# A change to a kernel

A Trainium2 kernel in raw Bass. Each change is traced through the code before it is run; then its result is given, and at the end why.

## The inputs

From the reference program:

~~~python
D_MODEL = 1024
BATCH = 1
SEQ = 512
DEPTH = 1
N_MEM = 256
D_MIX = D_MODEL
D_HYENA = D_MIX // 2
HYENA_GROUPS = 8
HYENA_ORDER = 2
D_MLSTM = D_MIX - D_HYENA
MLSTM_HEADS = 4
MLSTM_HEAD_DIM = D_MLSTM // MLSTM_HEADS
MLSTM_CHUNK = 64
FILTER_BANDS = 16
FILTER_EMB = 1 + 2 * FILTER_BANDS
FILTER_HIDDEN = 64
FILTER_DIRS = 2
FILTER_CH = HYENA_ORDER * FILTER_DIRS * D_HYENA
FILTER_OUT_SCALE = 0.05
DECAY_TARGET = 1e-2
SHORT_DECAY_PCT = 0.3
LONG_DECAY_PCT = 1.5
XATTN_HEADS = 4
XATTN_HEAD_DIM = D_MODEL // XATTN_HEADS
D_FF = 4 * D_MODEL
EPS = 1e-6
HY_COLS = (HYENA_ORDER + 1) * D_HYENA
ML_QK_COLS = 2 * D_MLSTM
ML_GATE_COLS = 4 * MLSTM_HEADS
D_IN_PROJ = HY_COLS + ML_QK_COLS + 2 * D_MLSTM + ML_GATE_COLS
DEPTH_2 = 2
CONV_WIDTH = 512
CONV_K = 3
SWA_HEADS = 8
SWA_KV_HEADS = 2
SWA_HEAD_DIM = 64
WINDOW = 128
SWA_BLOCK = 128
GLA_HEADS = 4
GLA_DK = 64
GLA_DV = 128
GLA_GATE_RANK = 16
GLA_GATE_TAU = 16.0
GLA_CHUNK = 64
MLA_HEADS = 4
MLA_Q_RANK = 256
MLA_NOPE = 64
def setup_inputs(seed=0):
    out = dict(first_inputs(seed))
    for name, value in second_inputs(seed + 1).items():
        if name != "x":
            out[name + "_2"] = value
    return out
def setup_inputs(seed=0):
    import zlib
    import numpy as np
    out = dict(_drawn_inputs(seed))
    spreads = {}
    factors = {'hy_filt_freq1': 8.0,
     'hy_filt_freq2': 8.0,
     'hy_norm_g': 4.785,
     'ml_conv_b': 5.215,
     'ml_norm_g': 4.918,
     'norm_x_g': 8.0,
     'norm_mem_g': 8.0,
     'norm_ff_g': 3.277,
     'ev_sinks_2': 8.0,
     'od_gla_b_gate_2': 7.186,
     'od_gla_norm_g_2': 8.0,
     'od_mla_q_norm_g_2': 8.0,
     'od_mla_kv_norm_g_2': 8.0}
    for name, (base, spread) in spreads.items():
        noise = np.random.default_rng([zlib.crc32(name.encode()), seed]).standard_normal(out[name].shape)
        drawn = base * np.exp(spread * noise) if base else spread * noise
        out[name] = jnp.asarray(drawn.astype(out[name].dtype))
    for name, factor in factors.items():
        out[name] = (out[name] * factor).astype(out[name].dtype)
    return out
~~~

## The kernel

This version passes the check below. Parts that the changes do not touch are left out, as marked.

~~~python
import math
from contextlib import ExitStack
import numpy as _np
import concourse.bass as bass
from concourse import mybir
P = 128
T = 512
D = 1024
KT = D // P
HALF = T // 2
HALVES = slice(0, HALF), slice(HALF, T)
N_MEM = 256
# ... lines 13 to 18 left out
GLU_GROUPS = 11
# ... lines 20 to 23 left out
N_PANELS = 15 + 4 + 16 + 2 * FF_GROUPS + 9 + 4 + 3 * GLU_GROUPS + 9 + 4 + 3 * GLU_GROUPS
# ... lines 25 to 37 left out
CONST = {}
N_CONST = 0
for _name, _n in CONST_LIST:
    CONST[_name] = (N_CONST, _n)
    N_CONST += _n
# ... lines 43 to 49 stand in the diff
ALU = mybir.AluOpType
ACT = mybir.ActivationFunctionType
AX = mybir.AxisListType.X
class Ring:
    def __init__(self, banks, done, free):
        self.banks, self.done, self.free, self.n, self.at = banks, done, free, 0, {}
    def take(self, key):
        assert key not in self.at, key
        self.at[key] = self.n
# ... lines 59 to 73 left out
def build(nc, x_in, mem_in, weights, params, small_w, const, dft, y_out):
    with ExitStack() as ctx:
# ... lines 76 to 78 left out
        def sem(name):
            if name not in sems:
                sems[name] = ctx.enter_context(nc.semaphore(name))
            return sems[name]
# ... lines 83 to 85 left out
        A = Ring(psum_a, sem("a_done"), [sem(f"a_free{i}") for i in range(4)])
        B = Ring(psum_b, sem("b_done"), [sem(f"b_free{i}") for i in range(3)])
        G = Ring(psum_b + [psum_den], sem("g_done"), [sem(f"g_free{i}") for i in range(4)])
        X = sb("X", KT, T)
# ... lines 90 to 108 left out
        ARENA = sb("ARENA", ARENA_N)
        def par(name, j=0, p=P):
            return PAR[0:p, PARAM[name][0] + j:PARAM[name][0] + j + 1]
# ... lines 112 to 176 left out
        NT = Arena(8192).take(8, T)
# ... lines 178 to 187 left out
        GLU_BLOCKS = block_parts(m.take(7 * BLOCK))
        GLU_SUMS = m.take(3 * BLOCK)
        GLU_V = four(ARENA[:, 7168:11264])
# ... lines 191 to 199 left out
        IN_ARENA, IN_MIX, IN_LAST, IN_LOW = (2, 3), (4, 5), 6, (7, 8)
# ... lines 201 to 245 left out
        panel_of = {}
# ... lines 247 to 258 left out
        def groups(b, heads, n):
# ... lines 260 to 286 left out
        FF = Mlp("ff", FF_GROUPS, False, "ff", "final", FF16, FF_BLOCKS, FF_SUMS, FF_V, IN_ARENA, 0)
        GLU0 = Mlp("glu0", GLU_GROUPS, True, "ln_mix0", "ln_ffn0", GLU16, GLU_BLOCKS, GLU_SUMS, GLU_V, IN_LOW, len(FF.pairs))
        GLU1 = Mlp("glu1", GLU_GROUPS, True, "ln_mix1", "ln_ffn1", GLU16, GLU_BLOCKS, GLU_SUMS, GLU_V, IN_LOW, len(FF.pairs) + len(GLU0.pairs))
        tiles_before = {"ff": 0, "glu0": 2 * FF_GROUPS, "glu1": 2 * FF_GROUPS + 2 * GLU_GROUPS}
        MLPS = {M.norm: n for n, M in enumerate((FF, GLU0, GLU1))}
        sums_before = lambda M, n: 3 * (M.seven[M.pairs[0][1]] + n)
        def seven_done(eng, n, name):
            eng.wait_ge(sem("seven_done"), 7 * n + PRODUCTS.index(name) + 1)
        NORMS = ("mix", "mem", "x", "ff", "final", "ln_mix0", "ln_ffn0", "ln_mix1", "ln_ffn1")
        NORMS_LN = NORMS[5:]
# ... lines 297 to 314 left out
        def _(pe):
# ... lines 316 to 395 left out
            def project(name, tiles, rhs, first_wait=None, head=None, homes=None, tail=None, middle=None, first=0):
# ... lines 397 to 441 left out
            def norm_sum(name, half):
# ... lines 443 to 445 left out
                for kt in range(0, KT, step):
                    if name in PAIRED:
                        pe.wait_ge(sem("pair_summed"), 4 * (2 * PAIRED.index(name) + half) + kt // 2 + 1)
# ... lines 449 to 452 left out
            def mean_sum(name, half):
                bank = reuse(B, ("mean", name, half))
                pe.wait_ge(sem("x_summed"), 2 * NORMS_LN.index(name) + half + 1)
# ... lines 456 to 764 left out
            def mlp(M):
                G16 = M.hidden
                half_panels([(M.name,) + key for key in M.head],
                            [lambda m, half, key=key: (M.name,) + key + (m, half) for key in M.head], M.homes, U16,
                            wait=low_halves(M.norm), **second_sums(M.norm))
                even, odd, first, second = slice(0, KT, 2), slice(1, KT, 2), *HALVES
                source = {"q1": (A11, lambda l: U16[:, l, even, first]), "q5": (S1, lambda l: V16[:, l, V5]),
                          "q2": (A12, lambda l: U16[:, l, odd, first]), "q6": (S2, lambda l: V16[:, l, V6]),
                          "q3": (S4, lambda l: U16[:, l, odd, second]), "q7": (S3, lambda l: V16[:, l, V7]),
                          "q4": (A22, lambda l: V16[:, l, V4])}
# ... lines 775 to 782 left out
                def first_five(key):
                    n, g = M.seven[key], len(released)
                    panel_of[(M.name,) + key] = g
                    home_of.append(IN_BLOCKS)
                    earlier.append(None)
                    released.append((sem("seven_done"), 7 * n + 7))
                    pe.wait_ge(sem("blocks_low"), 2 * n + 1)
                    if n:
# ... lines 791 to 811 stand in the diff
                before = None
                for plain, seven in M.pairs:
                    w, g = panel()
                    panel_of[(M.name,) + plain] = g
                    w = w.rearrange("p l (k c) -> p l k c", k=KT)
                    for m in range(2):
                        bank = reuse(A, (M.name,) + plain + (m,))
                        for kt in range(KT):
                            last = product(bank[:, :], lambda l: w[:, l, kt, m * P:(m + 1) * P], lambda l: U16[:, l, kt, :], kt == 0, kt == KT - 1)
                            if before and m == 0 and kt == KT // 2 - 1:
                                sixth(before)
                        last.then_inc(A.done, 1)
                        if before and m == 0:
                            seventh(before)
                    released[g] = A.done, A.n
                    first_five(seven)
                    before = seven
                kept = {}
                steps_done = [0]
                def weights(key, tiles):
                    if key not in kept:
                        w, g = panel(IN_LAST if key == M.down_panels[-1] else None)
                        panel_of[M.name, key] = g
# ... lines 835 to 841 left out
                for n, (key, tiles) in enumerate(M.low_steps):
                    w, g = weights(key, tiles)
                    final = n == len(M.low_steps) - 1
                    for m in range(4):
# ... lines 846 to 854 left out
                        if n == 0 and m == 0:
                            sixth(before)
                        elif n == 0 and m == 1:
                            seventh(before)
                    if not final:
                        step_done(g, last)
                    elif key != "both":
                        released[g] = A.done, A.n
                pe.wait_ge(sem("tile_21"), M.seven[before] + 1)
                pe.wait_ge(sem("tile_added"), 3 * M.seven[before] + 3)
# ... lines 865 to 877 left out
                end = len(M.high_steps) - 2
                for n in range(end):
# ... lines 880 to 883 left out
                for n in (end, end + 1):
                    for m in range(4):
                        last = part(n, m, 0)
                        if n > end and m % 2:
                            last.then_inc(A.done, 1)
                for m in range(4):
                    part(end, m, 1)
                    last = part(end + 1, m, 1)
# ... lines 892 to 894 left out
                for n in (end, end + 1):
                    released[weights(*M.high_steps[n])[1]] = A.done, A.n
            mlp(FF)
# ... lines 898 to 1089 left out
            mlp(GLU1)
# ... lines 1091 to 1096 left out
        BIAS = {"ln_mix0": "mix_b0", "ln_ffn0": "ffn_b0", "ln_mix1": "mix_b1", "ln_ffn1": "ffn_b1"}
# ... lines 1098 to 1100 left out
        in_nt = lambda kt, half: NT[:, kt, HALVES[half]]
        in_x = lambda kt, half: X[:, kt, HALVES[half]]
        in_mem = lambda kt, half: MEM[:, kt, :]
        @block.scalar
        def _(act):
# ... lines 1106 to 1125 left out
            def split(g):
                act.wait_ge(landed[g % 2], 16 * (g // 2 + 1))
                if earlier[g] is not None:
                    act.wait_ge(*released[earlier[g]])
                nc.scalar.activation(HOMES[home_of[g]][:, 0, :], W[g % 2][:, :], ACT.Copy, scale=W_SCALE).then_inc(sem("panel_high"), 1)
            def used(name, n=0):
                split(panel_of[name] + n + 2)
            def raw_high(M, key):
                n, g = M.seven[key], panel_of[(M.name,) + key]
# ... lines 1135 to 1139 left out
            def sums_high(M, key):
                act.wait_ge(sem("block_sum"), 4 * M.seven[key] + 3)
                nc.scalar.activation(M.blocks[:, 0, S1:S4 + 1].rearrange("p b k c -> p (b k c)"), M.sums, ACT.Copy, scale=W_SCALE)\
                    .then_inc(sem("blocks_high"), 1)
            def rest_high(M, key):
                n, g = M.seven[key], panel_of[(M.name,) + key]
                if n:
                    seven_done(act, n - 1, "q4")
# ... lines 1148 to 1155 stand in the diff
                seven_done(act, M.seven[key], ("q1", "q5", "q6")[i])
                bank = psum_b[(0, 2, 0)[i]]
                nc.scalar.activation(PART[i], bank[:, 0:HALF], ACT.Copy, scale=-DESCALE if i == 1 else DESCALE).then_inc(sem("part_read"), 1)
            def high(ready, n, out, src, signal, bias=None):
                act.wait_ge(ready, n)
# ... lines 1161 to 1164 left out
            def high_tile(name, half, kt, src, parts16):
                high(sem(f"gained_{name}"), 8 * half + kt + 1, parts16[:, 0, kt, HALVES[half]], src(kt, half), f"high_{name}")
            def norm(name, src, out, parts16, meanwhile):
# ... lines 1168 to 1191 left out
            def row_copies(R, b):
                for n, grp in enumerate(R.trans(b)):
# ... lines 1194 to 1201 left out
                    elif R is SWA and b:
                        last = nc.scalar.activation(PTE[:, 2 * h0:2 * h0 + 4, cols], whole, ACT.Copy)
                    elif R is SWA:
# ... lines 1205 to 1219 left out
            def first_tiles(M, j, half=None):
                cols, ext = (slice(0, T), ()) if half is None else (HALVES[half], (half,))
                for m in range(2):
                    key = (M.name, M.ups[0], j, m) + ext
                    when_done(act, A, key)
                    nc.scalar.activation(TS[:, 2 * (j % 2) + m, cols], A.bank(key)[:, 0:cols.stop - cols.start],
                                         ACT.Silu if M.gated else ACT.Relu, scale=DESCALE).then_inc(A.freed_sem(key), 1)
            def hidden_high(M, j, ms=(0, 1)):
                for m in ms:
                    if M.gated and j == 0:
                        when_free(act, A, (M.name, "up", 0, m, 1))
                    elif M.gated:
                        act.wait_ge(sem("gated_tile"), 2 * (M.seven["up", j] - len(FF.pairs)) + m + 1)
                        if m:
                            act.wait_ge(sem("tile_21"), M.seven["up", j] + 1)
                    else:
                        act.wait_ge(sem("relu_squared"), 2 * j + m + 1)
                    nc.scalar.activation(M.hidden[:, 0, 2 * j + m, :], GF[:, 2 * (j % 2) + m, :], ACT.Copy).then_inc(sem("hidden_high"), 1)
            def plain_tile(M, key, m):
                j = key[1]
                tile = (M.name,) + key + (m,)
                when_done(act, A, tile)
                nc.scalar.activation(TS[:, 2 * (j % 2) + m, :], A.bank(tile)[:, :], ACT.Silu if M.gated else ACT.Relu, scale=DESCALE)\
                    .then_inc(A.freed_sem(tile), 1)
            def tile_21(M, key):
                seven_done(act, M.seven[key], "q4")
                nc.scalar.activation(TS[:, 3, HALVES[0]], psum_b[0][:, 0:HALF], ACT.Copy, scale=-DESCALE).then_inc(sem("tile_21"), 1)
            def used_panels(M, keys):
                for key in keys:
                    split(panel_of[M.name, key] + 2)
            def mlp(M):
                if not M.gated:
                    first_tiles(M, 1, 0)
# ... lines 1253 to 1261 stand in the diff
                    sums_high(M, seven)
                    if before:
# ... lines 1264 to 1277 stand in the diff
                split(panel_of[(M.name,) + before] + 2)
                hidden_high(M, before[1], (0,))
                if not M.gated:
                    tile_21(M, before)
                hidden_high(M, before[1], (1,))
                used_panels(M, M.down_panels[:-3])
                act.wait_ge(sem("hidden_low"), tiles_before[M.name] + 2 * M.groups)
                used_panels(M, M.down_panels[-3:-2])
                if M.next_norm in HEAD:
                    for n in range(2):
                        split(head_panel(M.next_norm, n))
            def layer_norm(name, meanwhile=None):
                n = NORMS_LN.index(name)
                root_table()
                for half in range(2):
# ... lines 1293 to 1296 left out
                    for kt in range(KT):
                        x, bias = in_x(kt, half), par(BIAS[name], kt)
                        if name == "ln_ffn1":
                            high(sem(f"gained_{name}"), 8 * half + kt + 1, U[:, kt, HALVES[half]], x, "y_ready", bias)
                        elif kt % 2 == 0:
                            high(sem(f"gained_{name}"), 8 * half + kt + 1, U16[:, 0, kt, HALVES[half]], x, f"high_{name}", bias)
                        else:
                            act.wait_ge(sem(f"gained_{name}"), 8 * half + kt + 1)
                            nc.scalar.activation(U16[:, 0, kt, HALVES[half]], x, ACT.Identity, bias=bias)
                            nc.scalar.activation(x, x, ACT.Identity, bias=bias).then_inc(sem(f"high_{name}"), 1)
# ... lines 1307 to 1312 left out
            split(0)
            for kt in range(KT):
                high_tile("mix", 0, kt, in_qk, U16)
            split(1)
# ... lines 1317 to 1323 left out
            split(2)
# ... lines 1325 to 1330 left out
            def centre_tap(j):
                when_done(act, A, ("in", j))
                nc.scalar.activation(conv_tile(j), A.bank(("in", j))[:, :], ACT.Identity, bias=par("conv_b", j),
                                     scale=par("conv_w1", j)).then_inc(sem("centre_tap"), 1)
# ... lines 1335 to 1342 left out
            split(3)
# ... lines 1344 to 1376 left out
            for h in range(4):
# ... lines 1378 to 1388 left out
                for k, n in enumerate((3, 3, 2)):
# ... lines 1390 to 1392 left out
                    for d in range(2):
                        first, end = max(3 * k, 4 * d), min(3 * k + n, 4 * d + 4)
# ... lines 1395 to 1470 left out
            def high_tiles(name, parts16, tiles):
                for key, j, cols, q in tiles:
                    when_done(act, A, key)
                    nc.scalar.activation(parts16(0, j)[:, cols], A.bank(key)[:, 0:cols.stop - cols.start], ACT.Copy, scale=DESCALE)\
                        .then_inc(sem(f"high_{name}"), 1)
# ... lines 1476 to 1523 left out
            def output_high(name, tiles, first):
                for j in range(tiles):
                    when_done(act, A, (name, j))
                    nc.scalar.activation(MIX16[:, 0, first + j, :], A.bank((name, j))[:, :], ACT.Copy).then_inc(sem(f"high_{name}"), 1)
# ... lines 1528 to 1686 left out
            for n in range(2):
                split(head_panel("ln_mix1", n))
            layer_norm("ln_mix1", lambda: first_tiles(GLU1, 0, 0))
            mlp(GLU1)
            layer_norm("ln_ffn1")
        @block.vector
        def _(dve):
# ... lines 1694 to 1701 left out
            def split(g):
                home = HOMES[home_of[g]]
                dve.wait_ge(sem("panel_high"), g + 1)
                nc.vector.scalar_tensor_tensor(out=home[:, 1, :], in0=W[g % 2][:, :], scalar=W_SCALE, in1=home[:, 0, :],
                                               op0=ALU.mult, op1=ALU.subtract).then_inc(sem("panel_low"), 1)
            def block_sums(M, key):
                n, g = M.seven[key], panel_of[(M.name,) + key]
                block = lambda i: W[g % 2][:, i * BLOCK:(i + 1) * BLOCK]
                s1, s2, s4 = (M.sums[:, i * BLOCK:(i + 1) * BLOCK] for i in range(3))
                dve.wait_ge(landed[g % 2], 16 * (g // 2 + 1))
                nc.vector.tensor_tensor(s1, block(3), block(2), ALU.add).then_inc(sem("block_sum"), 1)
                dve.wait_ge(sem("block_sum"), 4 * n + 1)
                nc.vector.tensor_tensor(s2, s1, block(0), ALU.add).then_inc(sem("block_sum"), 1)
                dve.wait_ge(sem("block_sum"), 4 * n + 2)
                nc.vector.tensor_tensor(s4, s2, block(1), ALU.add).then_inc(sem("block_sum"), 1)
                nc.vector.tensor_tensor(block(3), block(3), block(0), ALU.add).then_inc(sem("block_sum"), 1)
            def block_low(M, first, end, src, high, n, signal):
                flat = lambda l: M.blocks[:, l, first:end].rearrange("p b k c -> p (b k c)")
                dve.wait_ge(sem(high), n)
                nc.vector.scalar_tensor_tensor(out=flat(1), in0=src, scalar=W_SCALE, in1=flat(0), op0=ALU.mult, op1=ALU.subtract)\
                    .then_inc(sem(signal), 1)
            def raw_low(M, key):
                n, g = M.seven[key], panel_of[(M.name,) + key]
                block_low(M, A11, A12 + 1, W[g % 2][:, 0:2 * BLOCK], "blocks_high", 2 * n + 1, "blocks_low")
            def sums_low(M, key):
                n = M.seven[key]
                block_low(M, S1, S4 + 1, M.sums, "blocks_high", 2 * n + 2, "blocks_low")
# ... lines 1729 to 1759 stand in the diff
                n, j = M.seven[key], key[1]
                dest = GF if M.gated else TS
                m, half = ((0, 0), (0, 1), (1, 1))[i]
                seven_done(dve, n, ("q2", "q3", "q7")[i])
                dve.wait_ge(sem("part_read"), 3 * n + (1, 3, 2)[i])
                if M.gated and j >= 2 and i != 1:
# ... lines 1766 to 1769 left out
            def finish(M, key, m):
                n, j = M.seven[key], key[1]
                at = 2 * (j % 2) + m
                if M.gated:
                    plain = (M.name, "gate", j, m)
                    when_free(dve, A, plain)
# ... lines 1776 to 1778 left out
                    else:
                        dve.wait_ge(sem("tile_added"), 3 * n + 3)
                        second = HALVES[1]
                        nc.vector.tensor_tensor(GF[:, at, second], GF[:, at, second], TS[:, at, second], ALU.mult).then_inc(sem("gated_tile"), 1)
# ... lines 1783 to 1785 left out
                else:
# ... lines 1787 to 1792 left out
                    nc.vector.scalar_tensor_tensor(out=GF[:, at, :], in0=TS[:, at, :], scalar=0.0, in1=TS[:, at, :], op0=ALU.max, op1=ALU.mult)\
                        .then_inc(sem("relu_squared"), 1)
            def used(name, n=0):
                split(panel_of[name] + n + 2)
# ... lines 1797 to 1799 left out
            def low(ready, n, out, src, high_part, signal):
                dve.wait_ge(sem(ready), n)
                nc.vector.tensor_tensor(out, src, high_part, ALU.subtract).then_inc(sem(signal), 1)
            def gain_tiles(name, half, src, out, gain, late={}):
                here = name in BIAS and name != "ln_ffn1"
                for kt in range(KT):
                    nc.vector.scalar_tensor_tensor(out=out(kt, half), in0=src(kt, half), scalar=par(gain, kt), in1=RINV[:, HALVES[half]],
                                                   op0=ALU.mult, op1=ALU.mult).then_inc(sem(f"gained_{name}"), 1)
                    if here and kt % 2:
                        x = out(kt - 1, half)
                        dve.wait_ge(sem(f"high_{name}"), 8 * half + kt)
                        nc.vector.scalar_tensor_tensor(out=U16[:, 1, kt - 1, HALVES[half]], in0=x, scalar=par(BIAS[name], kt - 1),
                                                       in1=U16[:, 0, kt - 1, HALVES[half]], op0=ALU.add, op1=ALU.subtract)\
# ... lines 1813 to 1816 left out
            def norm(name, src, out, gain):
                first, second = arrivals(name)
                at = sum_tile(name) + 1
                if SUMMED[name] in (FF, GLU0, GLU1):
                    at //= 2
                for add in first:
                    add()
                for half in range(2):
                    if name in NORMS_LN:
                        centre(name, half)
                    if half == 0:
                        for add in second[:at]:
                            add()
                    inverse(name, half)
                    assert half or len(late_at[name]) == len(second) - at
                    late = dict(zip(late_at[name], second[at:])) if half == 0 else {}
                    gain_tiles(name, half, src, out, gain, late)
            def arrivals(name):
                lists = [], []
                source = SUMMED[name]
                if source in (FF, GLU0, GLU1):
# ... lines 1838 to 1840 left out
                else:
                    for key, kt, cols, q in tile_list[source]:
                        def add(key=key, kt=kt, cols=cols, q=q):
# ... lines 1844 to 1846 left out
                            elif q == 0:
# ... lines 1848 to 1853 left out
            def centre(name, half):
# ... lines 1855 to 1859 left out
                for kt in range(KT):
                    nc.vector.tensor_tensor(X[:, kt, cols], X[:, kt, cols], MU[:, cols], ALU.subtract).then_inc(sem("centred"), 1)
            def output_low(name, tiles, first):
                for j in range(tiles):
                    key = (name, j)
                    dve.wait_ge(sem(f"high_{name}"), j + 1)
# ... lines 1866 to 1870 left out
            def low_tiles(name, parts16, tiles):
                for n, (key, j, cols, q) in enumerate(tiles):
                    dve.wait_ge(sem(f"high_{name}"), n + 1)
                    nc.vector.scalar_tensor_tensor(out=parts16(1, j)[:, cols], in0=A.bank(key)[:, 0:cols.stop - cols.start], scalar=DESCALE,
                                                   in1=parts16(0, j)[:, cols], op0=ALU.mult, op1=ALU.subtract).then_inc(A.freed_sem(key), 1)
                    if q is not None:
                        used(name, q)
            def add_tile(key, kt, cols):
                when_done(dve, A, key)
                nc.vector.scalar_tensor_tensor(out=X[:, kt, cols], in0=A.bank(key)[:, 0:cols.stop - cols.start], scalar=DESCALE,
                                               in1=X[:, kt, cols], op0=ALU.mult, op1=ALU.add).then_inc(A.freed_sem(key), 1)
            def add_pair(key, kt, cols):
                when_done(dve, A, key)
                x = X[:, kt:kt + 2, cols]
                nc.vector.scalar_tensor_tensor(out=x, in0=A.bank(key)[:, :].rearrange("p (a t) -> p a t", a=2), scalar=DESCALE,
                                               in1=x, op0=ALU.mult, op1=ALU.add).then_inc(A.freed_sem(key), 1)
            def row_max(R, b):
# ... lines 1888 to 1909 left out
                if R is SWA:
                    link(nc.vector.tensor_tensor(st[:, 0, :], st[:, 0, :], PAR[:, PARAM["sinks"][0]:PARAM["sinks"][0] + 8], ALU.max))
                    nc.vector.tensor_tensor(st[:, 3, :], PAR[:, PARAM["sinks"][0]:PARAM["sinks"][0] + 8], st[:, 0, :], ALU.subtract)
# ... lines 1913 to 1931 left out
            def used_panels(M, keys):
                for key in keys:
                    split(panel_of[M.name, key] + 2)
            def mlp(M, scaled=None):
                def hidden(j, half=None):
                    cols, ext = (slice(0, T), ()) if half is None else (HALVES[half], (half,))
                    n = cols.stop - cols.start
                    for m in range(2):
                        g = GF[:, 2 * (j % 2) + m, cols]
                        ts = TS[:, 2 * (j % 2) + m, cols]
                        up = (M.name, "up", j, m) + ext
                        if M.gated:
                            when_free(dve, A, (M.name, "gate", j, m) + ext)
                            when_done(dve, A, up)
                        else:
                            when_free(dve, A, up if half is None else up[:-1] + (1,))
                        if j >= 2:
                            dve.wait_ge(sem("hidden_low"), tiles_before[M.name] + 2 * (j - 2) + m + 1)
                        if M.gated:
                            nc.vector.scalar_tensor_tensor(out=g, in0=A.bank(up)[:, 0:n], scalar=DESCALE, in1=ts,
                                                           op0=ALU.mult, op1=ALU.mult).then_inc(A.freed_sem(up), 1)
                        else:
                            ins = nc.vector.tensor_tensor(g, ts, ts, ALU.mult)
                            if half != 0:
                                ins.then_inc(sem("relu_squared"), 1)
# ... lines 1957 to 1984 stand in the diff
                    if n + 1 < len(M.pairs):
                        block_sums(M, M.pairs[n + 1][1])
                    before = seven
                add_part(M, before, 1)
                finish(M, before, 0)
                split(panel_of[(M.name,) + before] + 2)
                add_part(M, before, 2)
                finish(M, before, 1)
# ... lines 1993 to 1999 left out
                if M.next_norm in HEAD:
                    for n in range(2):
                        split(head_panel(M.next_norm, n))
            def layer_norm(name):
                norm(name, in_x, in_x, GAIN[name])
# ... lines 2005 to 2007 left out
            for half in range(2):
                inverse("mix", half)
                gain_tiles("mix", half, in_x, in_qk, "norm_mix")
                if half == 0:
                    split(0)
# ... lines 2013 to 2015 left out
                if half == 0:
                    split(1)
            split(2)
            dve.wait_ge(sem("taps_scaled"), 1)
            taps_no = {j: n for n, j in enumerate((*range(12, 20), *range(12)))}
            def conv(j):
# ... lines 2022 to 2024 left out
                link(nc.vector.scalar_tensor_tensor(out=y[:, 1:T], in0=bank[:, 0:T - 1], scalar=par("conv_w0", j), in1=y[:, 1:T],
                                                    op0=ALU.mult, op1=ALU.add))
                nc.vector.scalar_tensor_tensor(out=y[:, 0:T - 1], in0=bank[:, 1:T], scalar=par("conv_w2", j), in1=y[:, 0:T - 1],
# ... lines 2028 to 2031 left out
            split(3)
            for n, bias in ((0, "gate_bi"), (1, "gate_bf")):
                when_done(dve, A, "gate")
                at = slice(64 * n, 64 * n + 64)
                nc.vector.tensor_scalar(ROWS[0:64, n, :], A.bank("gate")[at, :], DESCALE, par(bias, p=P)[at, :], ALU.mult, ALU.add)\
# ... lines 2037 to 2044 left out
            link(nc.vector.scalar_tensor_tensor(out=ROWS[0:64, 3, :], in0=ROWS[0:64, 1, :], scalar=0.0, in1=ROWS[0:64, 2, :],
                                                op0=ALU.min, op1=ALU.subtract))
# ... lines 2047 to 2051 left out
            link(nc.vector.tensor_tensor(ROWS[0:64, 0, :], ROWS[0:64, 0, :], ROWS[0:64, 4, :], ALU.subtract))
# ... lines 2053 to 2066 left out
            def sine_arg(n):
# ... lines 2068 to 2070 left out
                nc.vector.tensor_scalar(arg, B.bank(key)[0:64, :], par(f"filt_b{n + 1}", p=64), par(f"filt_f{n + 1}", p=64), ALU.add, ALU.mult)\
# ... lines 2072 to 2085 left out
            def decay_arg(h, n):
# ... lines 2087 to 2090 left out
                nc.vector.tensor_scalar(EXPW[:, d, spans[d](j)], A.bank(key)[:, spans[d](j)], AS[:, j, 32 * d + h:32 * d + h + 1], 0.0,
                                        ALU.subtract, ALU.max).then_inc(sem("decay_arg") if j < 3 else A.freed_sem(key), 1)
# ... lines 2093 to 2120 left out
            def taps(o, tt):
# ... lines 2122 to 2125 left out
                nc.vector.tensor_tensor(HD[:, tt, :], f, b, ALU.subtract).then_inc(sem("taps"), 1)
# ... lines 2127 to 2171 left out
            def ml_low(heads):
                for h in heads:
                    key = ("rn", "ml", h)
                    dve.wait_ge(sem("ml_high"), h + 1)
                    nc.vector.scalar_tensor_tensor(out=MIX16[:, 1, 4 + h, :], in0=B.bank(key)[:, :], scalar=par("ml_norm", h),
                                                   in1=MIX16[:, 0, 4 + h, :], op0=ALU.mult, op1=ALU.subtract).then_inc(B.freed_sem(key), 1)
            def butterflies(what, o, kt, middle=None):
                for part in range(2):
# ... lines 2180 to 2186 left out
                    even, odd = (what, o, kt, part, 0), (what, o, kt, part, 1)
# ... lines 2188 to 2191 left out
                    nc.vector.tensor_tensor(plus, e, A.bank(odd)[:, :], ALU.add).then_inc(A.freed_sem(odd), 1)
            def multiply(o, kt):
                when_free(dve, A, ("spec", o, kt, 1, 1))
                for sign in range(2):
# ... lines 2196 to 2207 left out
                    nc.vector.tensor_tensor(YC[tile], PR[0], PR[1], ALU.subtract).then_inc(sem("product"), 1)
# ... lines 2209 to 2252 left out
            first, second = arrivals("x")
# ... lines 2254 to 2264 left out
            def km_low(q):
                for j in (2 * q, 2 * q + 1):
                    dve.wait_ge(sem("high_km"), j + 1)
                    nc.vector.scalar_tensor_tensor(out=KM16[:, 1, j, :], in0=A.bank(("km", j))[:, 0:N_MEM], scalar=DESCALE,
                                                   in1=KM16[:, 0, j, :], op0=ALU.mult, op1=ALU.subtract).then_inc(A.freed_sem(("km", j)), 1)
            def qx_low(q):
                for j in (2 * q, 2 * q + 1):
                    dve.wait_ge(sem("high_qx"), j + 1)
                    nc.vector.scalar_tensor_tensor(out=QX16[:, 1, j, :], in0=A.bank(("qx", j))[:, :], scalar=DESCALE,
                                                   in1=QX16[:, 0, j, :], op0=ALU.mult, op1=ALU.subtract).then_inc(A.freed_sem(("qx", j)), 1)
# ... lines 2275 to 2327 left out
            def eq_low(q):
                for j in (2 * q, 2 * q + 1):
                    dve.wait_ge(sem("high_eq"), j + 1)
                    nc.vector.scalar_tensor_tensor(out=QE16[:, 1, j, :], in0=A.bank(("eq", j))[:, :], scalar=DESCALE,
                                                   in1=QE16[:, 0, j, :], op0=ALU.mult, op1=ALU.subtract).then_inc(A.freed_sem(("eq", j)), 1)
# ... lines 2333 to 2380 left out
            for t in range(2):
                key = ("gg", t)
                when_done(dve, A, key)
                nc.vector.tensor_scalar(LG[:, t, :], A.bank(key)[:, :], par("gla_b", t), None, ALU.add).then_inc(A.freed_sem(key), 1)
# ... lines 2385 to 2446 left out
            nc.vector.scalar_tensor_tensor(out=CQN[:, 0, :], in0=CQ[:, 0, :], scalar=par("q_norm", 0), in1=A.bank(("lat", 0))[:, :],
                                           op0=ALU.mult, op1=ALU.mult)
            scale_rows(("lat", 0), CQN[:, 1, :], CQ[:, 1, :], par("q_norm", 1))
            scale_rows(("lat", 1), CQN[:, 2, :], CKV[:, 0, :], par("kv_norm"))
# ... lines 2451 to 2481 left out
            for h in range(4):
                scale_rows(("rn", "gla", h), OGL[:, h, :], OGL[:, h, :], par("gla_norm"))
# ... lines 2484 to 2490 left out
            mlp(GLU1, 64)
            layer_norm("ln_ffn1")
        @block.gpsimd
        def _(pool):
# ... lines 2495 to 2507 left out
            def norm_low(name, src, parts16, halves=None):
                for half in (range(n_pieces(name)) if halves is None else halves):
                    for kt in range(KT):
                        pool.wait_ge(sem(f"high_{name}"), 8 * half + kt + 1)
                        out, high_part = parts16[:, 1, kt, HALVES[half]], parts16[:, 0, kt, HALVES[half]]
                        nc.gpsimd.tensor_tensor(out, src(kt, half), high_part, ALU.subtract).then_inc(sem(f"low_{name}"), 1)
# ... lines 2514 to 2530 left out
                nc.gpsimd.tensor_tensor(HT(tt), HT(tt), OG[:, tt, :].rearrange("p (a b) -> p a b", a=4), ALU.mult).then_inc(sem("ml_gated"), 1)
            for o in range(2):
                if o == 0:
                    when_free(pool, B, ("rn", "ml", 3))
                    pool.dma_start(IDFT[:, :, :, :], dft[:, 2048:4096].rearrange("p (a b c) -> p a b c", a=2, b=2)).then_inc(sem("idft_landed"), 16)
# ... lines 2536 to 2544 stand in the diff
            def odd_low(name):
                for half in range(2):
                    for kt in range(1, KT, 2):
                        pool.wait_ge(sem(f"high_{name}"), 8 * half + kt + 1)
                        nc.gpsimd.tensor_tensor(U16[:, 1, kt, HALVES[half]], in_x(kt, half), U16[:, 0, kt, HALVES[half]], ALU.subtract)\
                            .then_inc(sem(f"low_{name}"), 1)
            def rescale(name):
                if name in MLPS:
                    pool.wait_ge(sem("v_made"), 4 * MLPS[name] + 4)
                for n in range(2 * KT):
                    kt, half = n % KT, n // KT
                    x = in_x(kt, half)
                    if name not in NORMS_LN:
                        pool.wait_ge(sem(f"low_{name}"), n + 1)
                    elif kt % 2:
# ... lines 2560 to 2562 left out
                    if name in NORMS_LN and kt % 2 == 0:
                        nc.gpsimd.tensor_scalar(x, x, par(BIAS[name], kt), ALPHA, ALU.add, ALU.mult).then_inc(sem("scaled"), 1)
# ... lines 2565 to 2579 left out
                            link(ins)
                        else:
                            ins.then_inc(sem("x_summed"), 1)
            def layer_norm(name):
                sum_x(name, 0)
# ... lines 2585 to 2590 stand in the diff
                sum_pairs("final", half)
# ... lines 2592 to 2598 stand in the diff
            pool.memset(AT[64:P, 0:2560], 0.0).then_inc(sem("at_zeroed"), 1)
            pool.wait_ge(sem("at_zeroed"), 1)
            pool.wait_ge(sem("kr_ready"), 1)
            for h in range(4):
                nc.gpsimd.tensor_copy(KML[64:96, h, :], KR[64:96, 0, :]).then_inc(sem("mla_kr_ready"), 1)
            for h in range(4):
                when_free(pool, A, ("rn", "gla", h))
# ... lines 2606 to 2612 stand in the diff
            def load(g, i=None):
                if i is not None:
                    sp.wait_ge(sem("panel_low"), i * 2 + (g - 1))
                elif g >= 2:
                    sp.wait_ge(sem("panel_low"), g - 1)
                src = weights[g] if i is None else weights[i * 2 + g]
                sp.dma_start(W[g % 2][:, :], src).then_inc(landed[g % 2], 16)
            for n in range(4):
                sp.dma_start(X[:, 2 * n:2 * n + 2, HALVES[0]], x_in[:, 2 * n:2 * n + 2, HALVES[0]]).then_inc(sem(f"x_landed0_{n}"), 16)
            sp.wait_ge(sem("x_landed0_1"), 16)
            load(0)
            sp.dma_start(X[:, :, HALVES[1]], x_in[:, :, HALVES[1]]).then_inc(sem("x_landed1"), 16)
            load(1)
            pairs = (N_PANELS - 2) // 2
            with sp.Fori(0, pairs) as i:
                load(2, i)
                load(3, i)
            for g in range(2 + 2 * pairs, N_PANELS):
# ... lines 2631 to 2659 left out
def _seven_from(panels, first):
    return [_by_blocks(w) if n >= first and n % 2 else w for n, w in enumerate(panels)]
def _swiglu_panels(gate, up, down):
    return _seven_from([w for pair in zip(_panels_k8(gate), _panels_k8(up)) for w in pair], 3) + _down_panels(down)
def _weight_stream(a):
# ... lines 2665 to 2686 left out
    gq, gk, gv, glow, gr, cq, ckv, kr = _np.split(od, _np.cumsum([256, 256, 512, 16, 512, 256, 128]), axis=1)
# ... lines 2688 to 2727 left out
        at = 64 if f else 0
# ... lines 2729 to 2806 left out
~~~

## The check

Each version is built for the chip and then run in the instruction-level simulator with its race detector on. The run must end, and the outputs must be finite and agree with the reference within bounds. A version can fail by a data race, a semaphore race, a deadlock, NaN or inf, wrong values, a read of memory that it has not written, or a refusal by the build. The simulator fills memory that was never written with NaN and refuses most reads of bytes that still belong to an earlier tile.

## Change 1, to the kernel above

~~~diff
--- before.py
+++ after.py
@@ -43,7 +43,7 @@
 SMALL_W1, SMALL_W2, SMALL_W3, SMALL_GATE, N_SMALL = 0, 64, 128, 2176, 2432
 BLOCK = 512
 A11, A12, S1, S2, S4, A22, S3 = range(7)
-V5, V6, V4, V7 = range(4)
+V5, V6, V7, V4 = range(4)
 PRODUCTS = ("q1", "q5", "q2", "q6", "q3", "q7", "q4")
 F32 = mybir.dt.float32
 F16 = mybir.dt.float16
@@ -791,21 +791,24 @@
                         pe.wait_ge(sem("tile_21"), n)
                     one_of_seven("q1")
                     pe.wait_ge(sem("blocks_low"), 2 * n + 2)
-                    pe.wait_ge(sem("v_low"), 4 * MLPS[M.norm] + 4)
+                    pe.wait_ge(sem("v_low"), 4 * MLPS[M.norm] + 1)
                     if n:
                         pe.wait_ge(sem("tile_added"), 3 * n - 1)
                     one_of_seven("q5")
                     one_of_seven("q2")
                     pe.wait_ge(sem("part_read"), 3 * n + 1)
+                    pe.wait_ge(sem("v_low"), 4 * MLPS[M.norm] + 2)
                     one_of_seven("q6")
                     pe.wait_ge(sem("part_read"), 3 * n + 2)
                     one_of_seven("q3")
                 def sixth(key):
                     pe.wait_ge(sem("panel_low"), panel_of[(M.name,) + key] + 1)
                     pe.wait_ge(sem("part_read"), 3 * M.seven[key] + 3)
+                    pe.wait_ge(sem("v_low"), 4 * MLPS[M.norm] + 3)
                     one_of_seven("q7")
                 def seventh(key):
                     pe.wait_ge(sem("tile_added"), 3 * M.seven[key] + 3)
+                    pe.wait_ge(sem("v_low"), 4 * MLPS[M.norm] + 4)
                     one_of_seven("q4")
                 for key in [("mean", M.norm, 1), ("sum", M.norm, 0), ("sum", M.norm, 1)][0 if M.gated else 1:]:
                     pe.wait_ge(B.freed_sem(key), B.freed_at(key))
@@ -1148,8 +1151,8 @@
                 act.wait_ge(sem("block_sum"), 4 * n + 4)
                 nc.scalar.activation(M.blocks[:, 0, A22:S3 + 1].rearrange("p b k c -> p (b k c)"), W[g % 2][:, 2 * BLOCK:4 * BLOCK], ACT.Copy, scale=W_SCALE)\
                     .then_inc(sem("panel_high"), 1)
-            def v_high(M):
-                for v in (V5, V6, V4, V7):
+            def v_high(M, vs):
+                for v in vs:
                     act.wait_ge(sem("v_made"), 4 * MLPS[M.norm] + v + 1)
                     nc.scalar.activation(V16[:, 0, v], M.v32[:, v], ACT.Copy, scale=-1.0 if v == V7 else 1.0).then_inc(sem("v_high"), 1)
             def read_part(M, key, i):
@@ -1253,9 +1256,7 @@
                 split(head_panel(M.norm, 2))
                 for j in range(1 if M.gated else 2):
                     first_tiles(M, j, 1)
-                v_high(M)
-                for j in range(1 if M.gated else 2):
-                    hidden_high(M, j)
+                v_high(M, (V5, V6))
                 before = None
                 for plain, seven in M.pairs:
                     raw_high(M, seven)
@@ -1264,14 +1265,23 @@
                         hidden_high(M, before[1], (0,))
                         if not M.gated:
                             tile_21(M, before)
-                    plain_tile(M, plain, 0)
-                    rest_high(M, seven)
-                    if before:
+                        plain_tile(M, plain, 0)
+                        rest_high(M, seven)
                         hidden_high(M, before[1], (1,))
-                    split(panel_of[(M.name,) + seven] + 1)
-                    plain_tile(M, plain, 1)
-                    for i in range(3):
-                        read_part(M, seven, i)
+                        split(panel_of[(M.name,) + seven] + 1)
+                        plain_tile(M, plain, 1)
+                        for i in range(3):
+                            read_part(M, seven, i)
+                    else:
+                        rest_high(M, seven)
+                        plain_tile(M, plain, 0)
+                        split(panel_of[(M.name,) + seven] + 1)
+                        plain_tile(M, plain, 1)
+                        for i in range(3):
+                            read_part(M, seven, i)
+                        v_high(M, (V7, V4))
+                        for j in range(1 if M.gated else 2):
+                            hidden_high(M, j)
                     if not M.gated:
                         hidden_high(M, plain[1])
                     before = seven
@@ -1729,31 +1739,34 @@
             def rest_low(M, key):
                 g = panel_of[(M.name,) + key]
                 block_low(M, A22, S3 + 1, W[g % 2][:, 2 * BLOCK:4 * BLOCK], "panel_high", g + 1, "panel_low")
-            def v_made(M, src):
+            def v_made(M, src, v):
                 at = 4 * MLPS[M.norm]
                 even, odd, first, second = slice(0, KT, 2), slice(1, KT, 2), *HALVES
-                v5, v6, v4, v7 = (M.v32[:, v] for v in range(4))
-                dve.wait_ge(sem(f"high_{M.norm}"), 16)
-                dve.wait_ge(sem(f"gained_{M.norm}"), 16)
-                nc.vector.tensor_tensor(v5, src[:, even, first], src[:, even, second], ALU.subtract).then_inc(sem("v_made"), 1)
-                dve.wait_ge(sem("v_made"), at + 1)
-                nc.vector.scalar_tensor_tensor(out=v6, in0=v5, scalar=-1.0, in1=src[:, odd, second], op0=ALU.mult, op1=ALU.subtract)\
-                    .then_inc(sem("v_made"), 1)
-                dve.wait_ge(sem("v_made"), at + 2)
-                nc.vector.scalar_tensor_tensor(out=v4, in0=v6, scalar=-1.0, in1=src[:, odd, first], op0=ALU.mult, op1=ALU.subtract)\
-                    .then_inc(sem("v_made"), 1)
-                if M.norm in BIAS:
+                out = M.v32[:, v]
+                if v == V5:
+                    dve.wait_ge(sem(f"high_{M.norm}"), 16)
+                    dve.wait_ge(sem(f"gained_{M.norm}"), 16)
+                    last = nc.vector.tensor_tensor(out, src[:, even, first], src[:, even, second], ALU.subtract)
+                elif v == V6:
+                    dve.wait_ge(sem("v_made"), at + V5 + 1)
+                    last = nc.vector.scalar_tensor_tensor(out=out, in0=M.v32[:, V5], scalar=-1.0, in1=src[:, odd, second],
+                                                          op0=ALU.mult, op1=ALU.subtract)
+                elif v == V4:
+                    dve.wait_ge(sem("v_made"), at + V6 + 1)
+                    last = nc.vector.scalar_tensor_tensor(out=out, in0=M.v32[:, V6], scalar=-1.0, in1=src[:, odd, first],
+                                                          op0=ALU.mult, op1=ALU.subtract)
+                elif M.norm in BIAS:
                     for i in range(4):
-                        last = nc.vector.scalar_tensor_tensor(out=v7[:, i, :], in0=src[:, 2 * i, second], scalar=par(BIAS[M.norm], 2 * i),
+                        last = nc.vector.scalar_tensor_tensor(out=out[:, i, :], in0=src[:, 2 * i, second], scalar=par(BIAS[M.norm], 2 * i),
                                                               in1=src[:, 2 * i + 1, second], op0=ALU.add, op1=ALU.subtract)
                 else:
-                    last = nc.vector.tensor_tensor(v7, src[:, even, second], src[:, odd, second], ALU.subtract)
+                    last = nc.vector.tensor_tensor(out, src[:, even, second], src[:, odd, second], ALU.subtract)
                 last.then_inc(sem("v_made"), 1)
-            def v_low(M):
-                at = 4 * MLPS[M.norm]
-                for v in (V5, V6, V4, V7):
-                    dve.wait_ge(sem("v_high"), at + v + 1)
-                    dve.wait_ge(sem("v_made"), at + v + 1)
+            def v_low(M, vs):
+                at = 4 * MLPS[M.norm] + 1
+                for v in vs:
+                    dve.wait_ge(sem("v_high"), at + v)
+                    dve.wait_ge(sem("v_made"), at + v)
                     nc.vector.scalar_tensor_tensor(out=V16[:, 1, v], in0=M.v32[:, v], scalar=-1.0 if v == V7 else 1.0, in1=V16[:, 0, v],
                                                    op0=ALU.mult, op1=ALU.subtract).then_inc(sem("v_low"), 1)
             def add_part(M, key, i):
@@ -1957,28 +1970,36 @@
                 if M.gated:
                     hidden(0, 0)
                 split(head_panel(M.norm, 2))
-                v_made(M, X if M.gated else NT)
+                src = X if M.gated else NT
+                v_made(M, src, V5)
+                v_made(M, src, V6)
                 if M.gated:
                     hidden(0, 1)
-                else:
-                    for j in range(2):
-                        for half in range(2):
-                            hidden(j, half)
-                v_low(M)
-                block_sums(M, M.pairs[0][1])
+                v_low(M, (V5, V6))
                 before = None
                 for n, (plain, seven) in enumerate(M.pairs):
                     if before:
                         add_part(M, before, 1)
-                    raw_low(M, seven)
-                    if before:
+                        raw_low(M, seven)
                         finish(M, before, 0)
-                    sums_low(M, seven)
-                    if before:
                         add_part(M, before, 2)
+                        sums_low(M, seven)
                         finish(M, before, 1)
-                    rest_low(M, seven)
-                    split(panel_of[(M.name,) + seven] + 1)
+                        rest_low(M, seven)
+                        split(panel_of[(M.name,) + seven] + 1)
+                    else:
+                        raw_low(M, seven)
+                        block_sums(M, seven)
+                        sums_low(M, seven)
+                        rest_low(M, seven)
+                        split(panel_of[(M.name,) + seven] + 1)
+                        v_made(M, src, V7)
+                        v_made(M, src, V4)
+                        if not M.gated:
+                            for j in range(2):
+                                for half in range(2):
+                                    hidden(j, half)
+                        v_low(M, (V7, V4))
                     if not M.gated:
                         hidden(plain[1])
                     add_part(M, seven, 0)
@@ -2536,9 +2557,10 @@
                 for ct in range(4):
                     when_free(pool, A, ("y", o, ct))
                     nc.gpsimd.tensor_tensor(HY[:, ct, :], HY[:, ct, :], HY[:, 4 + 4 * o + ct, :], ALU.mult).then_inc(sem("z_gated"), 1)
-            def mlp(M):
-                pool.wait_ge(sem("v_made"), 4 * MLPS[M.norm] + 4)
-                for n in range(2 * M.groups):
+            def mlp(M, first=0, end=None):
+                if not M.gated:
+                    pool.wait_ge(sem("v_made"), 4 * MLPS[M.norm] + 4)
+                for n in range(first, end or 2 * M.groups):
                     pool.wait_ge(sem("hidden_high"), tiles_before[M.name] + n + 1)
                     nc.gpsimd.tensor_tensor(M.hidden[:, 1, n, :], GF[:, n % 4, :], M.hidden[:, 0, n, :], ALU.subtract)\
                         .then_inc(sem("hidden_low"), 1)
@@ -2585,6 +2607,8 @@
                 sum_x(name, 1)
                 if name != "ln_ffn1":
                     odd_low(name)
+                    if name in MLPS:
+                        mlp((GLU0, GLU1)[NORMS_LN.index(name) // 2], 0, 2)
                     rescale(name)
             mlp(FF)
             for half in range(2):
@@ -2592,7 +2616,7 @@
                 norm_low("final", in_x, U16, (half,))
             rescale("final")
             layer_norm("ln_mix0")
-            mlp(GLU0)
+            mlp(GLU0, 2)
             layer_norm("ln_ffn0")
             pool.wait_ge(sem("scaled"), 48)
             pool.wait_ge(*released[panel_of["gqk"] + 1])
@@ -2606,7 +2630,7 @@
                 when_free(pool, A, ("gr", h))
                 nc.gpsimd.tensor_tensor(OGL[:, h, :], OGL[:, h, :], GR[:, h, :], ALU.mult).then_inc(sem("gla_mixed"), 1)
             layer_norm("ln_mix1")
-            mlp(GLU1)
+            mlp(GLU1, 2)
             layer_norm("ln_ffn1")
         @block.sync
         def _(sp):
~~~

### Trace

1. Inventory of the diff.
- Constants: V7 takes index 2 and V4 index 3 in `V16` and `M.v32`.
- PE: the single wait for `v_low` +4 becomes +1 before q5, +2 before q6, +3 before q7 and +4 before q4.
- ACT: `v_high` takes a list. `v_high(V7, V4)` and the head `hidden_high` calls move behind the first pair's `rest_high`, both `plain_tile` calls, a `split` and three `read_part` calls.
- DVE: `v_made` and `v_low` are split per tile. `block_sums` moves into the first pair. For FF, the head `hidden(j, half)` calls move behind `rest_low`, `split` and `v_made`. For later pairs, `add_part(before, 2)` precedes `sums_low`.
- Pool: `mlp` takes a range, waits for `v_made` only when not gated, and runs GLU tiles 0 and 1 before `rescale`.

2. Do counts and tiles agree after the renumbering? DVE makes V5, V6, V7, V4, so `v_made` passes at+1 to at+4 in that order. V6 waits at+V5+1 = at+1, and V4 waits at+V6+1 = at+2, which covers its input `M.v32[:, V6]`. In `v_low`, `at` is 4n+1, so V5 waits for 4n+1 and V4 for 4n+4. On PE, q5, q6, q7 and q4 need low parts 1, 2, 3 and 4. `source` indexes by name. These agree.

3. Can the first pair of a GLU hang? ACT reaches `v_high(V7, V4)` after `read_part` 0 to 2, which wait for q1, q5 and q6. PE's q6 needs `part_read` 3n+1 and `v_low` +2; q5 needs `v_low` +1, `blocks_low` 2n+2 and old `tile_added` 3n-1. DVE issued V5 and V6 low before the loop, and raw, sums and rest low depend only on ACT's `raw_high`, `sums_high` and `rest_high`, all ahead of `read_part`. DVE's `split` waits for ACT's `split`, also ahead of `read_part`. q7 and q4 belong to the next pair on PE. No cycle shows.

4. Can pool hang? `mlp(GLU0, 0, 2)` waits for two `hidden_high`, which ACT issues after `v_high(V7, V4)`, whose `v_made` comes from DVE without needing this call or anything after it on pool. `rescale` follows and still waits for `v_made` +4, so X is not altered under V7 or V4. Later `mlp(GLU0, 2)` starts at n = 2, so all tiles are covered once. The dropped `v_made` wait is implied by `hidden_high` behind `v_high(V4)` on ACT.

5. Later pairs: does moving `add_part(before, 2)` ahead of `sums_low` stall? It needs q7, and `sixth` waits for `panel_low` of the earlier panel, `part_read` 3n+3 and `v_low` +3. None needs the next pair's `sums_low`. `seventh` needs `tile_added` 3n+3, which now comes sooner. That holds.

6. First pair, `block_sums` after `raw_low`: it rewrites `block(3)` of W, while `raw_low` reads `W[..., 0:2 * BLOCK]`. `rest_high` waits for `block_sum` 4n+4. Disjoint and ordered.

7. Next, the TS buffer in FF. Head tiles: ACT's `first_tiles(M, j, half)` for j = 0, 1 writes `TS[:, 2 * (j % 2) + m, cols]`, so slots 0, 1 (j=0) and 2, 3 (j=1) are full. They are read by DVE in `hidden(j, half)`, `nc.vector.tensor_tensor(g, ts, ts, ALU.mult)`. Before the change, ACT ran `hidden_high(M, 0)` and `hidden_high(M, 1)`, each with `act.wait_ge(sem("relu_squared"), 2 * j + m + 1)`, ahead of the loop. Those waits also protected TS from `plain_tile`. The diff moves them behind it.

8. What does `plain_tile(M, plain, 0)` of FF's first pair write? `TS[:, 2 * (j % 2) + 0, :]`. All four slots hold head tiles, so any j hits a live one; with the head holding j = 0 and 1 the first plain j is 2, giving slots 0 and 1. Its only wait is `when_done(act, A, tile)`. Could PE's completion imply that DVE had squared the heads? PE's bank reuse in A waits for the head tiles to be freed, but in the non-gated case `first_tiles` on ACT frees them with `.then_inc(A.freed_sem(key), 1)`, not DVE. The products use `U16` and a panel that DVE splits. `panel()` is left out; the printed `split(head_panel(M.norm, 2))`, before `v_made`, appears to supply that panel. The reading `hidden` comes much later.

9. Order on slot 0: ACT's `plain_tile(…, 0)` precedes ACT's `split(...+1)`, and DVE's `split` waits for that `panel_high` before running `hidden(0, 0)`. ScalarE's queue is strict FIFO, so slot 0 is replaced before it is squared: tile (0,0) would get the square of tile (2,0).

10. Slot 1: after its `split`, ACT issues `plain_tile(M, plain, 1)`, writing `TS[:, 1, :]`. DVE, released by that same `panel_high`, goes through `split`, `v_made(V7)`, `v_made(V4)` and then `hidden(0, 0)` with m = 1, reading `TS[:, 1, HALVES[0]]`. `hidden` waits through `when_free` for the head tile of A only, freed long before; j < 2 takes no `hidden_low` wait. ACT has no `relu_squared` wait before that write. Neither side waits for the other, so this write and this read of TS slot 1 are unordered. The skill's architecture overview says engines are independent processors tied only by semaphores.

11. Does the same trouble reach GLU? The head is only j = 0, in slots 0 and 1, and `hidden(0, 0)` and `hidden(0, 1)` remain before the loop. The first plain j is 1, slots 2 and 3. No overlap there. What `FF_BLOCKS` and `FF_V` share memory with is in omitted lines and cannot be settled.

12. Weighing: counts and the wait graph hold, so no hang is expected. FF should fail at its first pair: slot 1 of TS has an ACT write unordered with DVE's reads, on every schedule, and slot 0 is lost as well. The race detector should report the race while the run is under way, before any final comparison could show wrong values. The forecast is a data race, with wrong values as the second candidate.

Verdict before the run: it fails with a data race (chance of passing: 4 in 100).

### Result

The version failed with a data race.

~~~text
RaceCondition: Single-core race (core 0)
READ(ARENA) without proper synchronization with prior op WRITE(ARENA) which is Activation instruction #400, but this READ is only synchronized with Activation instructions through #399.
Prior Instruction I-14351 : ACT Activation wait:S[a_done]>=184 out=[dt.float32@ARENA_set+16896:[[20800, 128], [1, 512]]] in=[dt.float32@psum_a3_set:[[512, 128], [1, 512]], 0, 0.0009765625, 0] func=ActivationFunctionType.Relu  update:S[a_free3]++1
Current Instruction I-17062 : DVE TensorTensor wait:S[a_free3]>=45 out=[dt.float32@ARENA_set+18944:[[20800, 128], [1, 256]]] in=[dt.float32@ARENA_set+16896:[[20800, 128], [1, 256]], dt.float32@ARENA_set+16896:[[20800, 128], [1, 256]]] op=AluOpType.mult 
~~~

## Trying a fix

Step 10 holds: Activation #400 is `plain_tile(M, plain, 1)` writing TS slot 1 at 16896; the TensorTensor is `hidden(0, 0)`, m = 1. Its wait, `a_free3` >= 45, frees only the head tile. Squares must precede ACT's `split`; `plain_tile` must wait for them, covering step 9's slot 0.

~~~diff
--- before.py
+++ after.py
@@ -1275,4 +1275,6 @@
                     else:
                         rest_high(M, seven)
+                        if not M.gated:
+                            act.wait_ge(sem("relu_squared"), 2)
                         plain_tile(M, plain, 0)
                         split(panel_of[(M.name,) + seven] + 1)
@@ -1993,11 +1995,11 @@
                         sums_low(M, seven)
                         rest_low(M, seven)
-                        split(panel_of[(M.name,) + seven] + 1)
-                        v_made(M, src, V7)
-                        v_made(M, src, V4)
                         if not M.gated:
                             for j in range(2):
                                 for half in range(2):
                                     hidden(j, half)
+                        split(panel_of[(M.name,) + seven] + 1)
+                        v_made(M, src, V7)
+                        v_made(M, src, V4)
                         v_low(M, (V7, V4))
                     if not M.gated:
~~~

The second `relu_squared` increment follows all reads of slots 0 and 1, so both `plain_tile` writes come after them. DVE's squares need only the head tiles and `rest_high`, which precede ACT's new wait, so no cycle appears. Slots 2 and 3 are next written by DVE itself. The remaining risk is arena aliasing in left-out lines, where blocks or sums could overwrite something that V7 or V4 still needs. A pass is likelier than not. Chance of passing: 77 in 100.

The patched version passed the check.

The pass confirms that the patch cures the fault in the simulator; it was not run on a chip. Neither hunk was tested alone. The forecast's "Slots 2 and 3 are next written by DVE itself" is false: ACT's `tile_21` next writes the first half of slot 3, behind `hidden_high` waits. The patch gives up squaring FF's heads after V7 and V4, and `plain_tile` 0 also awaits slot 1's squares.

## Why change 1 failed

The Trainium skill's "Trainium Architecture — The Big Picture" gives the rule: engines run in parallel and only semaphores order them. Before the change, the `relu_squared` waits inside the head `hidden_high` calls stood ahead of `plain_tile` and protected TS. On a chip the version of change 1 would be harmed too, since slot 0 is lost even where every access to it is ordered.

The trace in hindsight. The forecast was right. Steps 7, 8 and 10 decided it: the displaced `relu_squared` waits, the bare `when_done`, and DVE's late read of TS slot 1. The width of ARENA supports the slot: with 20800 columns, four 512-wide GF slots cannot begin at 18944, so the output there is slot 1 or later. Step 8's first plain j = 2 was inferred with the pair list left out, and its remark on `panel()` and step 11's GLU pairs also rest on left-out lines. The patched version's pass supports steps 3 to 6 in the simulator, as it keeps those orders. Step 9's overwrite of slot 0 before squaring was never reported by a run; in the patched version ACT waits for `relu_squared` >= 2 before it writes either slot.

To carry over. When a block of calls that contains semaphore waits is moved later on one engine, list which buffers those waits protected from the writes now ahead of them. When a wait is put back, check that the awaited work on the other engine stands before anything that needs this engine's later instructions.
